# Hybrid stick-breaking and forgetting attention step with routed mixture-of-experts feed-forward

A Trainium2 kernel in raw Bass, and a series of changes to it. Each change is traced through the code, then its result is given.

The kernel processes 256 prompt tokens and 8 single-token samples through query projection, two kinds of attention over 8 heads each, an output projection, a routed expert layer and a final norm. Attention runs 8 turns; each turn handles one head of each kind for the prompt and, interleaved with it, one sample's 16 cached pages, which the sync engine streams through the four-slot rings `kring` and `vring`. The tensor engine works in eight PSUM banks, the scalar and vector engines evacuate and transform them, and gpsimd prepares selectors and issues the gathers. Within a phase, order between engines comes from explicit semaphores, whose wait values in the turn loops grow with the turn number, and `Steps` makes an engine wait for its own earlier instruction. At the end of each of the first three phases `done_with` clears the semaphores in that phase's table, `A`, `S` or `C`.

## The inputs

The reference program's inputs, by name, type and shape:

~~~text
x_prompt: float32 [1, 256, 2048]
x_sample: float32 [8, 1, 2048]
cache_sb_k: float32 [1, 160, 128, 8, 128]
cache_sb_v: float32 [1, 160, 128, 8, 128]
cache_fox_k: float32 [1, 160, 128, 8, 128]
cache_fox_v: float32 [1, 160, 128, 8, 128]
cache_fox_logf: float32 [1, 160, 128, 8]
page_table: int32 [8, 16]
norm_attn_g: float32 [1, 2048]
w_in: float32 [1, 2048, 6152]
b_forget: float32 [1, 8]
g_sb_out: float32 [1, 1024]
g_fox_out: float32 [1, 1024]
w_out: float32 [1, 2048, 2048]
norm_ffn_g: float32 [1, 2048]
w_router_group: float32 [1, 2048, 4]
b_router_group: float32 [1, 4]
w_router_expert: float32 [1, 4, 2048, 8]
b_router_expert: float32 [1, 4, 8]
w_expert_gate: float32 [1, 32, 2048, 256]
w_expert_up: float32 [1, 32, 2048, 256]
w_expert_down: float32 [1, 32, 256, 2048]
norm_final_g: float32 [2048]
~~~

## The kernel

This version passes the check below. Parts that the changes do not touch are left out, as marked.

~~~python
from contextlib import ExitStack
import concourse.bass as bass
from concourse import mybir
F32 = mybir.dt.float32
I32 = mybir.dt.int32
ALU = mybir.AluOpType
ACT = mybir.ActivationFunctionType
AX = mybir.AxisListType.X
P = 128
D = 2048
SEQ = 256
NB = 8
T = SEQ + NB
HD = 128
H = 8
KC = D // P
PAGES = 16
SCALE = HD ** -0.5
EPS = 1e-6
NG = 4
EPG = 8
NE = NG * EPG
FE = D // 8
SLOTS = 64
EXTRA = 8
BLOCKS = NE + EXTRA
PAIRS = BLOCKS // 2
NEG = -1.0e30
TILES = [(0, P), (P, P), (SEQ, NB)]
class Steps:
    def __init__(self, eng, sem):
        self.eng, self.sem, self.base, self.n = eng, sem, 0, 0
    def step(self, ins):
        self.n += 1
        ins.then_inc(self.sem, 1)
        self.eng.wait_ge(self.sem, self.base + self.n)
    def enter(self, i, per_turn):
        self.start = self.base + self.n
        self.base, self.n, self.per_turn = self.start + i * per_turn, 0, per_turn
    def leave(self, turns):
        assert self.n == self.per_turn, f"steps in a turn: {self.n}, not {self.per_turn}"
        self.base, self.n = self.start + turns * self.per_turn, 0
def done_with(nc, sems):
    nc.clear_and_free_semaphores(list(sems.values()))
    nc.all_engine_barrier()
def at(buf, i, lo, hi):
    return buf[:, bass.ds(i, 1), lo:hi].rearrange("p a f -> p (a f)")
def over(ap, n):
    s = list(ap.shape)
    return ap.rearrange("p (a o) -> p a o", o=1).to_broadcast([s[0], s[1], n])
def hybrid_step(nc, a, outs, u_rows, h_rows, y_rows):
    (y_prompt, y_sample, sbk_p, sbv_p, fxk_p, fxv_p, logf_p, sbk_s, sbv_s, fxk_s, fxv_s, logf_s) = outs
    ctx = ExitStack()
    with ctx:
        def sem(name):
            return nc.alloc_semaphore(name=name)
        def sb(name, shape, dt=F32, where=ctx):
            return where.enter_context(nc.sbuf_tensor(name, shape, dt))
        bank = [ctx.enter_context(nc.psum_tensor(f"bank{i}", [P, 512], F32)) for i in range(8)]
# ... lines 60 to 72 left out
        G_ATTN, G_FFN, G_GRP = 0, 16, 32
# ... lines 74 to 84 left out
        FB = sb("FB", [P, NB, H * PAGES], where=bctx)
# ... lines 86 to 100 left out
        LFT = sb("LFT", [P, H * P], where=actx)
        ltot = sb("ltot", [P, H], where=actx)
        totb = sb("totb", [P, H, P], where=actx)
        A = {n: sem("a_" + n) for n in (
# ... lines 105 to 107 left out
        with nc.Block() as block:
            @block.sync
            def _(sp):
                for t, (lo, n) in enumerate(TILES):
                    src = a["x_prompt"][0, lo:lo + n] if t < 2 else a["x_sample"].rearrange("b s d -> (b s) d")
                    sp.dma_start(xrow[0:n, t, :], src).then_inc(A[f"x{t}"], 16)
                for i, (name, r0, r1) in enumerate((("norm_attn_g", 0, 16), ("norm_ffn_g", 16, 32),
                                                    ("g_sb_out", 32, 40), ("g_fox_out", 40, 48))):
                    sp.dma_start(grow[r0:r1, :], a[name][0].rearrange("(c p) -> c p", p=P)).then_inc(A["g_in"], 16)
                for n in range(8):
                    if n >= 4:
                        sp.wait_ge(A["q_done"], 2 * (n - 4) + 2)
                    c0 = (n // 4) * 3 * H * HD + (n % 4) * 256
                    sp.dma_start(wq[:, n % 4, :, :], w_in[:, :, c0:c0 + 256]).then_inc(A[f"w{n % 4}"], 16)
                sp.wait_ge(A["lf"], 1)
                sp.dma_start(logf_p[0, 0].rearrange("(t p) h -> p t h", p=P), lf[:, 0:2, :]).then_inc(A["lst"], 16)
                sp.dma_start(logf_s[0].rearrange("b s h -> (b s) h"), lf[0:NB, 2, :]).then_inc(A["lst"], 16)
                sp.wait_ge(A["lst"], 32)
# ... lines 126 to 156 left out
            def _(act):
                own = Steps(act, A["act"])
                act.dma_start(ptc[:, :], a["pages"].rearrange("a (n o) -> (a n) o", o=1)).then_inc(A["ptc_in"], 16)
                act.dma_start(ptr[:, :], a["pages"]).then_inc(A["pt_in"], 16)
                act.dma_start(wf[:, :, :], w_in[:, :, 6 * H * HD:6 * H * HD + H]).then_inc(A["wf_in"], 16)
                act.dma_start(bf[:, :], a["b_forget"].to_broadcast([P, H])).then_inc(A["bf_in"], 16)
                act.dma_start(wr[:, :, 0:NG], a["w_router_group"][0].rearrange("(c p) g -> p c g", p=P)).then_inc(A["wr_in"], 16)
                for g in range(NG):
                    act.dma_start(wr[:, :, NG + g * EPG:NG + (g + 1) * EPG],
                                  a["w_router_expert"][0, g].rearrange("(c p) e -> p c e", p=P)).then_inc(A["wr_in"], 16)
                act.dma_start(br[:, 0:NG], a["b_router_group"].to_broadcast([P, NG])).then_inc(A["wr_in"], 16)
                act.dma_start(br[:, NG:NG + NE],
                              a["b_router_expert"].rearrange("l g e -> l (g e)").to_broadcast([P, NE])).then_inc(A["wr_in"], 16)
                act.wait_ge(A["tcopy"], KC)
                nc.scalar.activation(sq[:, :], xT[:, :, :].rearrange("p c t -> p (c t)"), ACT.Square).then_inc(A["sq"], 1)
# ... lines 172 to 176 left out
                nc.scalar.activation(fa[:, :], fa[:, :], ACT.Ln, bias=1.0).then_inc(A["fln"], 1)
                with act.Fori(0, 2) as r:
                    for i in range(H):
                        act.wait_ge(A["q_done"], H * r + i + 1)
                        nc.scalar.activation(at(qo, H * r + i, 0, T), bank[i][:, 0:T], ACT.Copy).then_inc(A["q_evac"], 1)
                act.wait_ge(A["wr_in"], 16 * 7)
                act.wait_ge(A["pt_in"], 16)
            @block.tensor
            def _(pe):
                pe.wait_ge(s_const, 1)
                for t in range(3):
                    pe.wait_ge(A[f"x{t}"], 16)
                for c in range(KC):
# ... lines 190 to 203 left out
                    for c in range(KC):
                        mm = pe.matmul(bank[6][0:n, t * H:(t + 1) * H], xn[:, c, lo:lo + n], wf[:, c, :],
                                       start=(c == 0), stop=(c == KC - 1))
                mm.then_inc(A["f"], 1)
                pe.wait_ge(A["fl"], 2)
                with pe.Fori(0, 2) as r:
                    pe.wait_ge(A["q_evac"], H * r)
                    for j in range(4):
                        pe.wait_ge(A[f"w{j}"], 16 * r + 16)
                        for m in range(2):
                            for c in range(KC):
                                mm = pe.matmul(bank[2 * j + m][:, 0:T], wq[:, j, c, m * P:(m + 1) * P], xn[:, c, :],
                                               start=(c == 0), stop=(c == KC - 1))
                            mm.then_inc(A["q_done"], 1)
                pe.wait_ge(A["q_evac"], 2 * H)
                for h in range(2 * H):
                    mm = pe.transpose(bank[h // 4][0:NB, (h % 4) * P:(h % 4 + 1) * P], qo[:, h, SEQ:T], ident[:, :])
                mm.then_inc(A["qr"], 1)
                pe.wait_ge(A["lfg"], 16)
                lv = lfr[:, :].rearrange("n (p h) -> n h p", h=H)
                for h in range(H):
# ... lines 225 to 228 left out
                pe.matmul(bank[6][0:H, P:SEQ], lf[:, 0, :], ones[:, :], start=True, stop=False)
                pe.matmul(bank[6][0:H, P:SEQ], lf[:, 1, :], tri_le[:, :], start=False, stop=True).then_inc(A["ct"], 1)
                pe.wait_ge(A["ltc"], 2)
                pe.wait_ge(A["tot"], 1)
# ... lines 233 to 292 left out
DVE_TURN = 22
ACT_TURN = 4
def attention(nc, a, ident, ones, tri_ge, tri_lt, neg_sb, neg_fx, pick, seg, xn, qo, lf, qrow, cTs, FB, ptr,
# ... lines 296 to 298 left out
    with ctx:
        def sb(name, shape, dt=F32):
            return ctx.enter_context(nc.sbuf_tensor(name, shape, dt))
# ... lines 302 to 323 left out
        Z = sb("Z", [P, 2, H, PAGES])
# ... lines 325 to 334 left out
        PR = sb("PR", [P, 2, PAGES, 32])
        MX = sb("MX", [P, NB, H])
        DEN = sb("DEN", [P, NB, H])
        OF = sb("OF", [P, NB, H])
        QK = sb("QK", [P, H, NB])
        VN = sb("VN", [P, H, NB])
# ... lines 341 to 343 left out
        S = {n: sem("b_" + n) for n in (
# ... lines 345 to 352 left out
        GR = PAGES // 4
# ... lines 354 to 356 left out
        def _(sp):
            def load(kv, page, slot):
                ring, s = (kring, S[f"k{slot}"]) if kv == 0 else (vring, S[f"v{slot}"])
                for g in range(2):
                    sp.dma_start(ring[:, slot, g, :],
                                 caches[kv][g][bass.ds(page, 1)].rearrange("a p f -> (a p) f")).then_inc(s, 16)
            def page_of(i):
                return sp.value_load(ptr[0:1, bass.ds(i, 1)], min_val=0, max_val=n_phys - 1)
            def keys(g, first=False):
                for u in range(4):
                    if not first:
                        sp.wait_ge(S["kused"], 4 * (g - 1) + u + 1)
                    load(0, page_of(4 * g + u), u)
            def both(g, first=False):
                for u in range(4):
                    if not first:
                        sp.wait_ge(S["vused"], 4 * (g - GR - 1) + u + 1)
                    load(1, page_of(4 * (g - GR) + u), u)
                    sp.wait_ge(S["kused"], 4 * (g - 1) + u + 1)
                    load(0, page_of(4 * g + u), u)
            keys(0, first=True)
            with sp.Fori(1, GR) as g:
                keys(g)
            both(GR, first=True)
            with sp.Fori(GR + 1, NB * GR) as g:
                both(g)
            with sp.Fori(NB * GR, (NB + 1) * GR) as g:
                for u in range(4):
                    sp.wait_ge(S["vused"], 4 * (g - GR - 1) + u + 1)
                    load(1, page_of(4 * (g - GR) + u), u)
        @block.gpsimd
        def _(pool):
            own = Steps(pool, S["pool"])
            own.step(pool.memset(PR[:, :, :, :], 0.0))
            pool.memset(sp_h[:, :, :], 0.0).then_inc(S["pad"], 1)
            def select_sample(n, first=False):
                if not first:
                    pool.wait_ge(S["bcast"], n)
                pool.tensor_copy(sel[:, :], ident[0:NB, bass.ds(n, 1)].to_broadcast([NB, P])).then_inc(S["sel"], 1)
            select_sample(0, first=True)
            select_sample(1)
            def turn(b, last):
                pool.wait_ge(S["cm"], b)
                pool.wait_ge(S["fxz"], b)
                pool.tensor_copy(qf[:, :], at(qo, b + H, 0, SEQ)).then_inc(S["qf"], 1)
                own.step(pool.tensor_copy(ecol[:, :], ident[0:H, bass.ds(b, 1)]))
                pool.tensor_tensor(cm[:, :], cTs[:, :], ecol[:, 0:1].to_broadcast([H, SEQ]), ALU.mult).then_inc(S["cm"], 1)
                if not last:
                    select_sample(b + 2)
            with pool.Fori(0, NB - 1) as b:
                own.enter(b, 1)
                turn(b, False)
            own.leave(NB - 1)
            turn(NB - 1, True)
        @block.tensor
        def _(pe):
            def project(i, b):
                pe.wait_ge(S[f"w{i % 2}"], 32 * b + 16 * (i // 2) + 16)
                out = bank[4 + i % 2]
                for c in range(KC):
                    mm = pe.matmul(out[:, 0:T], wkv[:, i % 2, c, :], xn[:, c, :], start=(c == 0), stop=(c == KC - 1))
                mm.then_inc(S[f"proj{i}"], 1)
            def rows(i, src, out, b):
# ... lines 420 to 422 left out
                mm.then_inc(S[f"tr{i}"], 1)
            def values(b, q):
                for u in range(4):
                    t = 4 * q + u
                    pe.wait_ge(S[f"v{u}"], 32 * (4 * b + q + 1))
                    for g in range(2):
                        for half in range(2):
                            mm = pe.matmul(bank[2 * g + half][32 * u:32 * u + 32, :], PR[:, g, t, :],
                                           vring[:, u, g, half * 512:(half + 1) * 512],
                                           start=(t < 4), stop=(t >= PAGES - 4))
                    mm.then_inc(S["vused"], 1)
            def broadcast(n):
                pe.wait_ge(S["sel"], n + 1)
# ... lines 436 to 438 left out
            def weights(n, extract):
# ... lines 440 to 442 left out
                pe.matmul(bank[5][:, 0:P], tri_ge[:, :], sp_h[:, :, 1:PAGES + 1], start=True, stop=False)
                pe.matmul(bank[5][:, 0:P], ones[:, :], run[:, :, 0:PAGES], start=False, stop=True).then_inc(S["C2"], 1)
                pe.wait_ge(S["diag"], n + 1)
                pe.matmul(bank[4][:, P:P + H], ones[0:H, :], diag[:, :], start=True, stop=True).then_inc(S["mb"], 1)
# ... lines 447 to 453 left out
            def outputs(b):
                pe.wait_ge(S["osum"], 4 * b + 4)
                pe.wait_ge(S["sboc"], b + 1)
                for i in range(2 * H):
                    mm = pe.matmul(bank[6][:, i:i + 1], osum[:, i // 4, (i % 4) * P:(i % 4 + 1) * P],
                                   pick[:, i % H:i % H + 1], start=True, stop=True)
                mm.then_inc(S["ext"], 1)
            def prompt_out(row, w, out, done):
                pe.matmul(out[:, 0:SEQ], row[:, 0, :], w[:, 0:SEQ], start=True, stop=False)
                pe.matmul(out[:, P:SEQ], row[:, 1, :], w[:, SEQ:384], start=False, stop=True).then_inc(S[done], 1)
            def turn(b, last):
                pe.wait_ge(S["qb"], 4 * (b + 2))
                project(0, b)
                project(1, b)
                pe.wait_ge(S["w_sb"], b + 1)
                pe.wait_ge(S["w_fx"], b + 1)
                values(b, 0)
                rows(0, kT[0], bank[6], b)
                rows(1, vT[0], bank[7], b)
                pe.wait_ge(S["kv0"], b + 1)
                project(2, b)
                project(3, b)
                pe.wait_ge(S["row0"], b + 1)
                pe.matmul(bank[6][:, 0:SEQ], kT[0][:, 0:P], at(qo, b, 0, SEQ), start=True, stop=True)
                pe.matmul(bank[6][:, SEQ:384], kT[0][:, P:SEQ], at(qo, b, P, SEQ), start=True, stop=True).then_inc(S["sbz"], 1)
                values(b, 1)
                pe.wait_ge(S["row1"], b + 1)
                rows(2, kT[1], bank[7], b)
                rows(3, vT[1], bank[4], b)
                pe.wait_ge(S["kv3"], b + 1)
                pe.wait_ge(S["qf"], b + 1)
                pe.wait_ge(S["cm"], b + 1)
                pe.matmul(bank[5][:, 0:P], qf[:, 0:P], kT[1][:, 0:P], start=True, stop=False)
                pe.matmul(bank[5][:, 0:P], ones[0:H, :], cm[:, 0:P], start=False, stop=True)
                pe.matmul(bank[5][:, P:384], qf[:, P:SEQ], kT[1][:, 0:SEQ], start=True, stop=False)
                pe.matmul(bank[5][:, P:384], ones[0:H, :], cm[:, :], start=False, stop=True).then_inc(S["fxz"], 1)
                pe.wait_ge(S["row2"], b + 1)
                pe.wait_ge(S["sp"], b + 1)
# ... lines 492 to 510 left out
                    pe.wait_ge(S["fxoc"], b + 1)
                    broadcast(b + 2)
            broadcast(0)
            pe.wait_ge(S["qb"], 4)
            weights(0, False)
            broadcast(1)
            with pe.Fori(0, NB - 1) as b:
                turn(b, False)
            turn(NB - 1, True)
            pe.wait_ge(S["own_kv"], 2 * NB)
            pe.matmul(bank[4][:, 0:64], ones[:, :], QK[:, :, :], start=True, stop=True)
            pe.wait_ge(S["lfd"], 1)
            pe.matmul(bank[4][:, 64:128], ones[0:NB, :], dlf[:, :, :], start=True, stop=True).then_inc(S["done1"], 1)
        @block.scalar
        def _(act):
            own = Steps(act, S["act"])
            def load_w(i, b):
                c0 = (1 + i % 2 + 3 * (i // 2)) * H * HD
                src = w_in[:, :, c0:c0 + H * HD].rearrange("p c (h d) -> h p c d", d=HD)
                act.dma_start(wkv[:, i % 2, :, :], src[bass.ds(b, 1)].rearrange("a p c d -> (a p) c d")).then_inc(S[f"w{i % 2}"], 16)
            def copy(out, src, done):
                nc.scalar.activation(out, src, ACT.Copy).then_inc(S[done], 1)
            def softplus_1(out, z):
                own.step(nc.scalar.activation(out, z, ACT.Abs, scale=SCALE))
                own.step(nc.scalar.activation(out, out, ACT.Exp, scale=-1.0))
                return nc.scalar.activation(out, out, ACT.Ln, bias=1.0)
            def store(i, row, out_p, out_s, b):
                act.wait_ge(S[f"row{i}"], b + 1)
                act.dma_start(out_p[0, 0].rearrange("(t p) h d -> h p t d", p=P)[bass.ds(b, 1)].rearrange("a p t d -> (a p) t d"),
                               row[:, 0:2, :]).then_inc(S[f"st{i}"], 16)
                act.dma_start(out_s[0].rearrange("b s h d -> h (b s) d")[bass.ds(b, 1)].rearrange("a b d -> (a b) d"),
                               row[0:NB, 2, :]).then_inc(S[f"st{i}"], 16)
            def sample_softplus(n):
                act.wait_ge(S["kused"], PAGES * (n + 1))
                softplus_1(zs[:, :], Z[:, 0, :, :].rearrange("p h j -> p (h j)")).then_inc(S["ssl"], 1)
            def sample_weights(n):
                for g, src, ready, done in ((1, zx, "zx", "w_fx"), (0, ts, "ts", "w_sb")):
                    act.wait_ge(S[ready], n + 1)
# ... lines 549 to 554 left out
            def turn(b, last):
                act.wait_ge(S["proj0"], b + 1)
                copy(kT[0][:, :], bank[4][:, 0:T], "kv0")
                load_w(2, b)
                act.wait_ge(S["proj1"], b + 1)
                copy(vT[0][:, :], bank[5][:, 0:T], "kv1")
                load_w(3, b)
                act.wait_ge(S["proj2"], b + 1)
                act.wait_ge(S["own_kv"], 2 * b)
                copy(kT[1][:, :], bank[4][:, 0:T], "kv2")
                if not last:
                    load_w(0, b + 1)
                act.wait_ge(S["proj3"], b + 1)
                copy(vT[1][:, :], bank[5][:, 0:T], "kv3")
                if not last:
                    load_w(1, b + 1)
                act.wait_ge(S["sbz"], b + 1)
                softplus_1(stay[:, :], bank[6][:, 0:384]).then_inc(S["sln"], 1)
                act.wait_ge(S["t"], b + 1)
                nc.scalar.activation(att[:, :], att[:, :], ACT.Exp).then_inc(S["at"], 1)
                store(0, krow[0], sbk_p, sbk_s, b)
                store(1, vrow[0], sbv_p, sbv_s, b)
                store(2, krow[1], fxk_p, fxk_s, b)
                store(3, vrow[1], fxv_p, fxv_s, b)
                act.wait_ge(S["zf"], b + 1)
                nc.scalar.activation(pf[:, 0:P], zf[:, 0:P], ACT.Exp, bias=nmax[:, 0:1], accum_out=rsum[:, 0:1]).then_inc(S["fp"], 1)
                nc.scalar.activation(pf[:, P:384], zf[:, P:384], ACT.Exp, bias=nmax[:, 1:2], accum_out=rsum[:, 1:2]).then_inc(S["fp"], 1)
                act.wait_ge(S["sbo"], b + 1)
                copy(at(qo, b, 0, SEQ), bank[6][:, 0:SEQ], "sboc")
                act.wait_ge(S["tp"], b + 1)
                copy(pT[:, :], bank[4][:, 0:384], "pT")
                act.wait_ge(S["fxo"], b + 1)
                act.wait_ge(S["qf"], b + 1)
                copy(at(qo, b + H, 0, SEQ), bank[7][:, 0:SEQ], "fxoc")
                if not last:
                    sample_softplus(b + 1)
                act.wait_ge(S["vused"], PAGES * (b + 1))
                act.wait_ge(S["ext"], b)
                for i in range(4):
                    copy(osum[:, i, :], bank[i][:, :], "osum")
                if not last:
                    sample_weights(b + 1)
                    queries(b + 2)
            load_w(0, 0)
            load_w(1, 0)
            queries(0)
            sample_softplus(0)
            act.wait_ge(S["pad"], 1)
            sample_weights(0)
            act.wait_ge(S["kused"], PAGES)
            queries(1)
            with act.Fori(0, NB - 1) as b:
                own.enter(b, ACT_TURN)
                turn(b, False)
            own.leave(NB - 1)
            turn(NB - 1, True)
            for i in range(4):
                act.wait_ge(S[f"st{i}"], 32 * NB)
            act.wait_ge(S["done2"], 1)
            nc.scalar.activation(ab[:, :, :], ab[:, :, :], ACT.Exp).then_inc(S["done3"], 1)
        @block.vector
        def _(dve):
            own = Steps(dve, S["dve"])
            def score(n, q):
                if q == 0:
                    dve.wait_ge(S["qb"], 4 * (n + 1))
                for u in range(4):
                    dve.wait_ge(S[f"k{u}"], 32 * (4 * n + q + 1))
                    for g in range(2):
                        for h in range(H):
                            k = kring[:, u, g, h * HD:(h + 1) * HD]
                            ins = dve.tensor_tensor_reduce(k, k, qb[:, (g * H + h) * HD:(g * H + h + 1) * HD], 1.0, 0.0,
                                                           ALU.mult, ALU.add, Z[:, g, h, 4 * q + u:4 * q + u + 1])
                    ins.then_inc(S["kused"], 1)
            def by_head(x):
                return x.rearrange("p (h j) -> p h j", j=PAGES)
            z_sb = Z[:, 0, :, :].rearrange("p h j -> p (h j)")
            z_fx = Z[:, 1, :, :].rearrange("p h j -> p (h j)")
            def weights(n, extract):
                dve.wait_ge(S["kused"], PAGES * (n + 1))
                own.step(dve.scalar_tensor_tensor(out=zx[:, :], in0=z_fx, scalar=SCALE,
                                                  in1=FB[:, bass.ds(n, 1), :].rearrange("p a f -> p (a f)"),
                                                  op0=ALU.mult, op1=ALU.add))
                dve.tensor_reduce(mxp[:, :], by_head(zx[:, :]), AX, ALU.max).then_inc(S["mx"], 1)
                own.step(dve.tensor_scalar(zr[:, :], z_sb, SCALE, 0.0, ALU.mult, ALU.max))
                dve.wait_ge(S["ssl"], n + 1)
# ... lines 641 to 645 left out
                own.step(dve.tensor_reduce(m8[:, :], bank[4][0:H, 0:P], AX, ALU.max))
                dve.tensor_scalar(diag[:, :], ident[0:H, 0:H], m8[:, 0:1], None, ALU.mult).then_inc(S["diag"], 1)
                dve.wait_ge(S["C2"], n + 1)
                dve.scalar_tensor_tensor(out=ts[:, :], in0=z_sb, scalar=SCALE, in1=bank[5][:, 0:P],
# ... lines 650 to 653 left out
                dve.tensor_tensor(by_head(zx[:, :]), by_head(zx[:, :]), over(mx, PAGES), ALU.subtract).then_inc(S["zx"], 1)
                dve.wait_ge(S["w_fx"], n + 1)
                dve.tensor_reduce(dsum[:, :], PR[:, 1, :, 0:H].rearrange("p j h -> p h j"), AX, ALU.add).then_inc(S["dsum"], 1)
                if extract:
                    outputs(n - 1)
                dve.wait_ge(S["den"], n + 1)
                dve.tensor_copy(DEN[:, bass.ds(n, 1), :].rearrange("p a h -> p (a h)"), bank[5][:, 256:256 + H]).then_inc(S["denc"], 1)
            def outputs(b):
                dve.wait_ge(S["ext"], b + 1)
                own.step(dve.tensor_copy(qo[:, 0:H, bass.ds(SEQ + b, 1)].rearrange("p h a -> p (h a)"), bank[6][:, 0:H]))
                dve.tensor_copy(OF[:, bass.ds(b, 1), :].rearrange("p a h -> p (a h)"), bank[6][:, H:2 * H]).then_inc(S["extc"], 1)
            def row_copy(i, src, row, b):
                dve.wait_ge(S[f"tr{i}"], b + 1)
                dve.wait_ge(S[f"st{i}"], 32 * b)
                own.step(dve.tensor_copy(row[:, 0:2, :], src[:, 0:SEQ].rearrange("p (t d) -> p t d", d=HD)))
                dve.tensor_copy(row[0:NB, 2, :], src[0:NB, SEQ:384]).then_inc(S[f"row{i}"], 1)
            def turn(b, last):
                def diag_op(buf, mask, op):
                    for lo in (0, SEQ):
                        ins = dve.tensor_tensor(buf[:, lo:lo + P], buf[:, lo:lo + P], mask[:, :], op)
# ... lines 674 to 676 left out
                if not last:
                    score(b + 1, 0)
                row_copy(0, bank[6], krow[0], b)
                row_copy(1, bank[7], vrow[0], b)
                if not last:
                    score(b + 1, 1)
                dve.wait_ge(S["sln"], b + 1)
                own.step(dve.tensor_scalar(pos_z[:, :], bank[6][:, 0:384], SCALE, 0.0, ALU.mult, ALU.max))
                own.step(dve.tensor_tensor(stay[:, :], stay[:, :], pos_z[:, :], ALU.add))
                diag_op(stay, tri_lt, ALU.mult).then_inc(S["sp"], 1)
                row_copy(2, bank[7], krow[1], b)
                row_copy(3, bank[4], vrow[1], b)
                dve.wait_ge(S["kv3"], b + 1)
                dve.tensor_tensor(QK[:, bass.ds(b, 1), :].rearrange("p a n -> p (a n)"), at(qo, b + H, SEQ, T), kT[1][:, SEQ:T],
                                  ALU.mult).then_inc(S["own_kv"], 1)
                dve.tensor_copy(VN[:, bass.ds(b, 1), :].rearrange("p a n -> p (a n)"), vT[1][:, SEQ:T]).then_inc(S["own_kv"], 1)
                if not last:
                    score(b + 1, 2)
# ... lines 695 to 698 left out
                diag_op(att, neg_sb, ALU.add).then_inc(S["t"], 1)
                dve.wait_ge(S["fxz"], b + 1)
                own.step(dve.tensor_scalar(zf[:, :], bank[5][:, 0:384], SCALE, None, ALU.mult))
                own.step(diag_op(zf, neg_fx, ALU.add))
                own.step(dve.tensor_reduce(nmax[:, 0:1], zf[:, 0:P], AX, ALU.max, negate=True))
                dve.tensor_reduce(nmax[:, 1:2], zf[:, P:384], AX, ALU.max, negate=True).then_inc(S["zf"], 1)
                dve.wait_ge(S["fp"], 2 * b + 2)
                own.step(dve.reciprocal(rinv[:, :], rsum[:, :]))
                own.step(dve.tensor_scalar(pf[:, 0:P], pf[:, 0:P], rinv[:, 0:1], None, ALU.mult))
                dve.tensor_scalar(pf[:, P:384], pf[:, P:384], rinv[:, 1:2], None, ALU.mult).then_inc(S["pn"], 1)
                if last:
                    outputs(b)
                else:
                    score(b + 1, 3)
                    weights(b + 1, True)
            dve.wait_ge(S["pad"], 1)
            for q in range(4):
                score(0, q)
            weights(0, False)
            with dve.Fori(0, NB - 1) as b:
                own.enter(b, DVE_TURN)
                turn(b, False)
            own.leave(NB - 1)
            turn(NB - 1, True)
            idh = ident[0:NB, 0:NB].rearrange("b (h n) -> b h n", h=1).to_broadcast([NB, H, NB])
            dve.tensor_tensor(dlf[:, :, :], over(lf[0:NB, 2, :], NB), idh, ALU.mult).then_inc(S["lfd"], 1)
            dve.wait_ge(S["done1"], 1)
            def hb(x):
                return x[:, :].rearrange("p (h b) -> p h b", b=NB)
# ... lines 728 to 748 left out
G_FFN, G_GRP = 16, 32
ROUTE_BIG = 1.0e30
def ffn(nc, ctx, a, ident, ones, tri_lt, gcol, xT, xn, qo, wr, br, bank, sem, y_prompt, y_sample,
        u_rows, h_rows, y_rows):
    def sb(name, shape, dt=F32, where=ctx):
        return where.enter_context(nc.sbuf_tensor(name, shape, dt))
# ... lines 755 to 760 left out
    SLOT = [4, 5, 0, 1, 2, 3]
    FIRST = [3, 3, 3, 3, 1, 1]
    W = [sem(f"w_slot{i}") for i in range(6)]
# ... lines 764 to 817 left out
    C = {n: sem("c_" + n) for n in (
# ... lines 819 to 822 left out
    with nc.Block() as block:
        @block.sync
        def _(sp):
            load_expert(sp, 0, 0)
            load_expert(sp, 1, 0)
            for j in range(8):
                if j >= 4:
                    sp.wait_ge(C["o_done"], 2 * (j - 4) + 2)
                sp.dma_start(ws[:, j % 4, :].rearrange("p (c n) -> p c n", n=256),
                             w_out[:, :, j * 256:(j + 1) * 256]).then_inc(W[j % 4], 16)
            for k in range(2, 6):
                sp.wait_ge(C["o_done"], 2 * (4 + SLOT[k]) + 2)
                load_expert(sp, k, k // 3)
        @block.gpsimd
        def _(pool):
            own = Steps(pool, C["pool"])
            own.step(pool.iota(io32[:, :], [[1, P]], base=0, channel_multiplier=0))
            own.step(pool.tensor_copy(iota[:, :], io32[:, :]))
            own.step(pool.iota(toki[:, :], [[P, 3]], base=0, channel_multiplier=1))
            own.step(pool.tensor_copy(tok[:, :], toki[:, :]))
            own.step(pool.tensor_scalar(valid[:, :], tok[:, :], float(T), None, ALU.is_lt))
            own.step(pool.tensor_scalar(thr[:, :], iota[:, 0:4], float(SLOTS), float(SLOTS), ALU.mult, ALU.add))
            pool.memset(lg[:, :, :], 0.0).then_inc(C["iota"], 1)
        @block.tensor
        def _(pe):
# ... lines 848 to 850 left out
                mm.then_inc(C[done], 1)
            pe.wait_ge(C["sq"], 1)
            column_sums(bank[0][:, 0:T], xn, 0, H, "ss")
            column_sums(bank[1][:, 0:T], xn, H, H, "ss")
            pe.wait_ge(C["on"], 2 * H)
            with pe.Fori(0, 2) as r:
                pe.wait_ge(C["h"], 8 * r)
                for j in range(4):
                    pe.wait_ge(W[j], 16 * r + 16)
                    for m in range(2):
                        for c in range(KC):
                            mm = pe.matmul(bank[2 * j + m][:, 0:T], ws[:, j, c * 256 + m * P:c * 256 + (m + 1) * P],
                                           qo[:, c, :], start=(c == 0), stop=(c == KC - 1))
                        mm.then_inc(C["o_done"], 1)
            pe.wait_ge(C["sq2"], 1)
            column_sums(bank[0][:, 0:T], qo, 0, KC, "ss2")
            pe.wait_ge(C["un"], KC)
            for t, (lo, n) in enumerate(TILES):
                for c in range(KC):
                    mm = pe.matmul(bank[1][0:n, t * 36:(t + 1) * 36], xn[:, c, lo:lo + n], wr[:, c, :],
                                   start=(c == 0), stop=(c == KC - 1))
# ... lines 872 to 900 left out
        def _(act):
            act.wait_ge(C["gg"], 1)
            nc.scalar.activation(xn[:, :, :].rearrange("p c t -> p (c t)"), qo[:, :, :].rearrange("p c t -> p (c t)"),
                                 ACT.Square).then_inc(C["sq"], 1)
            act.wait_ge(C["ms"], 2)
            nc.scalar.activation(rst[:, :, :], rst[:, :, :], ACT.Sqrt).then_inc(C["sqrt"], 1)
            act.wait_ge(C["h"], KC)
            nc.scalar.activation(qo[:, :, :].rearrange("p c t -> p (c t)"), xT[:, :, :].rearrange("p c t -> p (c t)"),
                                 ACT.Square).then_inc(C["sq2"], 1)
            act.wait_ge(C["ms2"], 1)
            nc.scalar.activation(rst[:, 0, :], rst[:, 0, :], ACT.Sqrt).then_inc(C["sqrt2"], 1)
            i = 0
            for dst in (u_rows, h_rows):
                for lo, n in TILES:
                    s = (i // 4) % 2
                    if i >= 8:
                        act.wait_ge(C[f"rst{s}"], 16 * (i // 8))
                    for k in range(4):
                        act.wait_ge(C["rt"], i + 1)
                        nc.scalar.activation(stage[0:n, s, k * 512:(k + 1) * 512], bank[4 + k][0:n, :], ACT.Copy).then_inc(C["rcopy"], 1)
                        i += 1
                    act.wait_ge(C["rcopy"], i)
                    act.dma_start(dst[lo:lo + n, :], stage[0:n, s, :]).then_inc(C[f"rst{s}"], 16)
            act.wait_ge(C["rst0"], 48)
            act.wait_ge(C["rst1"], 48)
            act.wait_ge(C["act"], 1)
            nc.scalar.activation(r2[:, :, :], r2[:, :, :], ACT.Exp).then_inc(C["gg"], 1)
# ... lines 928 to 1046 left out
            own.step(dve.tensor_copy(idx[:, :], bank[0][:, 0:PAIRS + 1]))
    cctx.close()
    done_with(nc, C)
    dctx = ExitStack()
    xg = sb("xg", [P, D], where=dctx)
    xgT = sb("xgT", [P, KC, P], where=dctx)
    gu = [sb(f"gu{k}", [P, 256], where=dctx) for k in range(2)]
    si = [sb(f"si{k}", [P, 2, SLOTS], where=dctx) for k in range(2)]
    hT = [sb(f"hT{k}", [P, 2, SLOTS], where=dctx) for k in range(2)]
    ys = [sb(f"ys{k}", [P, 1024], where=dctx) for k in range(2)]
    E = {n: sem("d_" + n) for n in (
        "xg xgp xgT gu0 gu1 guc0 guc1 t0 t1 si0 si1 h0 h1 y0 y1 yc0 yc1 yst0 yst1").split()}
    yv = y_rows.rearrange("(n s) d -> n s d", s=SLOTS)
    EXP_PAIRS = NE // 2
    with nc.Block() as block:
        @block.sync
        def _(sp):
            def free(k, n):
                sp.wait_ge(E[f"gu{k // 3}"] if k % 3 < 2 else E[f"y{k // 3}"], n)
            with sp.Fori(1, EXP_PAIRS) as n:
                for k in range(6):
                    free(k, n)
                    load_expert(sp, k, 2 * n + k // 3)
            with sp.Fori(EXP_PAIRS, PAIRS) as n:
                for blk_ in range(2):
                    i = (n - EXP_PAIRS) * 2 + blk_
                    e = sp.value_load(extra[0:1, 0, bass.ds(i, 1)], min_val=0, max_val=NE - 1)
                    used = sp.value_load(extra[0:1, 1, bass.ds(i, 1)], min_val=0, max_val=1)
                    for k in range(3 * blk_, 3 * blk_ + 3):
                        free(k, n)
                        load_expert(sp, k, e, used)
        @block.gpsimd
        def _(pool):
            for n in range(PAIRS + 1):
                if n:
                    pool.wait_ge(E["xgp"], 4 * n)
                pool.indirect_dma_start(xg[:, :], None, u_rows,
                                        bass.IndirectOffsetOnAxis(ap=idx[:, n:n + 1], axis=0)).then_inc(E["xg"], 16)
            pool.wait_ge(E["xg"], 16 * (PAIRS + 1))
        @block.tensor
        def _(pe):
            def tokens(n):
                pe.wait_ge(E["xg"], 16 * n + 16)
                xv = xg[:, :].rearrange("s (p c) -> s c p", c=KC)
                for k in range(4):
                    for c in range(4):
                        mm = pe.transpose(bank[4 + k][:, c * P:(c + 1) * P], xv[:, 4 * k + c, :], ident[:, :])
                    mm.then_inc(E["xgp"], 1)
            def gate_up(k, n):
                wg, wu = SLOT[3 * k], SLOT[3 * k + 1]
# ... lines 1097 to 1148 left out
            def store(k, n):
                for half in range(2):
                    act.dma_start(yv[bass.ds(2 * n + k, 1), :, half * 1024:(half + 1) * 1024].rearrange("a s d -> (a s) d"),
                                  ys[k][half * SLOTS:(half + 1) * SLOTS, :]).then_inc(E[f"yst{k}"], 16)
# ... lines 1153 to 1168 left out
        def _(dve):
            with dve.Fori(0, PAIRS) as n:
                for k in range(2):
                    dve.wait_ge(E[f"gu{k}"], n + 1)
                    dve.wait_ge(E[f"t{k}"], n)
                    dve.tensor_copy(gu[k][:, :], bank[2 * k][:, 0:256]).then_inc(E[f"guc{k}"], 1)
                for k in range(2):
                    dve.wait_ge(E[f"si{k}"], n + 1)
                    dve.wait_ge(E[f"y{k}"], n)
                    uv = bank[2 * k + 1][:, 0:256].rearrange("p (j s) -> p j s", j=2)
                    dve.tensor_tensor(hT[k][:, :, :], si[k][:, :, :], uv[:, :, SLOTS:P], ALU.mult).then_inc(E[f"h{k}"], 1)
                dve.wait_ge(E["y0"], n + 1)
                dve.wait_ge(E["yst0"], 32 * n)
                for i in range(2):
                    dve.tensor_copy(ys[0][:, i * 512:(i + 1) * 512], bank[4 + i][:, :]).then_inc(E["yc0"], 1)
    dctx.close()
    wctx.close()
    with ExitStack() as ectx:
# ... lines 1187 to 1192 left out
        F = {n: sem("e_" + n) for n in "gf h0 h1 h2 g00 g01 g10 g11 g20 g21 sum sq ms sqrt out st dve".split()}
        with nc.Block() as block:
            @block.sync
            def _(sp):
                for t, (lo, n) in enumerate(TILES):
                    sp.dma_start(hr[0:n, t, :], h_rows[lo:lo + n, :]).then_inc(F[f"h{t}"], 16)
                sp.dma_start(gf[:, :], a["norm_final_g"].rearrange("(a d) -> a d", a=1).to_broadcast([P, D])).then_inc(F["gf"], 16)
                for t, (lo, n) in enumerate(TILES):
                    sp.wait_ge(F["out"], t + 1)
                    dst = y_prompt[0, lo:lo + n] if t < 2 else y_sample.rearrange("b s d -> (b s) d")
                    sp.dma_start(dst, hr[0:n, t, :]).then_inc(F["st"], 16)
                sp.wait_ge(F["st"], 48)
            @block.gpsimd
            def _(pool):
                for t, (lo, n) in enumerate(TILES):
                    for k in range(2):
                        pool.indirect_dma_start(yr[0:n, t, k, :], None, y_rows,
                                                bass.IndirectOffsetOnAxis(ap=place[0:n, t, k:k + 1], axis=0)).then_inc(F[f"g{t}{k}"], 16)
            @block.scalar
            def _(act):
                for t, (lo, n) in enumerate(TILES):
                    act.wait_ge(F["sum"], t + 1)
                    if t:
                        act.wait_ge(F["sq"], t)
                    nc.scalar.activation(junk[0:n, :], hr[0:n, t, :], ACT.Square, accum_out=ssq[0:n, t:t + 1]).then_inc(F["sq"], 1)
                    act.wait_ge(F["ms"], t + 1)
                    nc.scalar.activation(rms[0:n, t:t + 1], rms[0:n, t:t + 1], ACT.Sqrt).then_inc(F["sqrt"], 1)
            @block.vector
            def _(dve):
                own = Steps(dve, F["dve"])
                dve.wait_ge(F["gf"], 16)
                for t, (lo, n) in enumerate(TILES):
                    dve.wait_ge(F[f"h{t}"], 16)
                    for k in range(2):
                        dve.wait_ge(F[f"g{t}{k}"], 16)
                        ins = dve.scalar_tensor_tensor(out=hr[0:n, t, :], in0=yr[0:n, t, k, :], scalar=gates[0:n, t, k:k + 1],
                                                       in1=hr[0:n, t, :], op0=ALU.mult, op1=ALU.add)
                        if k == 0:
                            own.step(ins)
                        else:
                            ins.then_inc(F["sum"], 1)
                    dve.wait_ge(F["sq"], t + 1)
                    dve.tensor_scalar(rms[0:n, t:t + 1], ssq[0:n, t:t + 1], 1.0 / D, EPS, ALU.mult, ALU.add).then_inc(F["ms"], 1)
                    dve.wait_ge(F["sqrt"], t + 1)
                    own.step(dve.reciprocal(ssq[0:n, t:t + 1], rms[0:n, t:t + 1]))
                    dve.scalar_tensor_tensor(out=hr[0:n, t, :], in0=hr[0:n, t, :], scalar=ssq[0:n, t:t + 1],
                                             in1=gf[0:n, :], op0=ALU.mult, op1=ALU.mult).then_inc(F["out"], 1)
_INS = ["x_prompt", "x_sample", "cache_sb_k", "cache_sb_v", "cache_fox_k", "cache_fox_v", "cache_fox_logf",
# ... lines 1241 to 1243 left out
_KV_P, _KV_S = (1, 1, SEQ, H, HD), (1, NB, 1, H, HD)
_OUTS = [(1, SEQ, D), (NB, 1, D), _KV_P, _KV_P, _KV_P, _KV_P, (1, 1, SEQ, H), _KV_S, _KV_S, _KV_S, _KV_S, (1, NB, 1, H)]
def kernel(**inputs):
# ... lines 1247 to 1253 left out
    for name, x in data.items():
        arrays[f"in_{name}"] = x
        a[name] = nc.dram_tensor(f"in_{name}", x.shape, mybir.dt.from_np(x.dtype), kind="ExternalInput").ap()
    outs = [nc.dram_tensor(f"out_{i}", shape, F32, kind="ExternalOutput").ap() for i, shape in enumerate(_OUTS)]
    u_rows = nc.dram_tensor("u_rows", (T, D), F32).ap()
    h_rows = nc.dram_tensor("h_rows", (T, D), F32).ap()
    y_rows = nc.dram_tensor("y_rows", (BLOCKS * SLOTS, D), F32).ap()
# ... lines 1261 to 1264 left out
~~~

## The check

Each version is built for the chip and then run in the instruction-level simulator with its race detector on. The run must end, and the outputs must be finite and agree with the reference within bounds. A version can fail by a data race (a PSUM bank conflict among them), a semaphore race, a deadlock, NaN or inf, wrong values, a read of memory that it has not written, or a refusal by the build. The simulator fills memory that was never written with NaN and refuses most reads of bytes that still belong to an earlier tile.

## Change 1, to the kernel above

~~~diff
--- before.py
+++ after.py
@@ -207,7 +207,6 @@
                 mm.then_inc(A["f"], 1)
                 pe.wait_ge(A["fl"], 2)
                 with pe.Fori(0, 2) as r:
-                    pe.wait_ge(A["q_evac"], H * r)
                     for j in range(4):
                         pe.wait_ge(A[f"w{j}"], 16 * r + 16)
                         for m in range(2):
@@ -215,7 +214,7 @@
                                 mm = pe.matmul(bank[2 * j + m][:, 0:T], wq[:, j, c, m * P:(m + 1) * P], xn[:, c, :],
                                                start=(c == 0), stop=(c == KC - 1))
                             mm.then_inc(A["q_done"], 1)
-                pe.wait_ge(A["q_evac"], 2 * H)
+                    pe.wait_ge(A["q_evac"], H * r + H)
                 for h in range(2 * H):
                     mm = pe.transpose(bank[h // 4][0:NB, (h % 4) * P:(h % 4 + 1) * P], qo[:, h, SEQ:T], ident[:, :])
                 mm.then_inc(A["qr"], 1)
~~~

The change removes the tensor engine's wait on q_evac at the head of each turn of the projection loop and the one after the loop, and puts a wait for H * r + H at the end of each turn. Two things are to be checked: whether the second turn's matmuls overwrite each bank only after its copy into qo, and whether the transposes start only after all 2 * H copies.

In turn r the tensor engine fills `bank[2 * j + m]` for j from 0 to 3 and m from 0 to 1, so banks 0 to 7, and raises q_done once per bank. The scalar engine waits for `H * r + i + 1`, copies bank[i] into row H * r + i of qo and raises q_evac. The deleted head wait asked for 0 in turn 0 and so held nothing there. The new line at the end of turn 0 asks for 0 + 8 = 8, so all eight copies have finished before turn 1 issues its first matmul. That wait can be met: the copies need q_done 1 to 8, and sync's loads n = 4 to 7 need 2, 4, 6 and 8, all raised earlier in the turn.

At the end of turn 1 the line asks for 8 + 8 = 16, which is 2 * H and the whole count of two turns of eight copies. The transposes come next in the tensor stream, read rows 0 to 15 of qo and write banks 0 to 3. Rows and banks are both settled by then.

Verdict: it passes the check.

Result: the version passed the check.

## Change 2, to the kernel above

~~~diff
--- before.py
+++ after.py
@@ -180,7 +180,6 @@
                         act.wait_ge(A["q_done"], H * r + i + 1)
                         nc.scalar.activation(at(qo, H * r + i, 0, T), bank[i][:, 0:T], ACT.Copy).then_inc(A["q_evac"], 1)
                 act.wait_ge(A["wr_in"], 16 * 7)
-                act.wait_ge(A["pt_in"], 16)
             @block.tensor
             def _(pe):
                 pe.wait_ge(s_const, 1)
@@ -393,6 +392,13 @@
                 if not first:
                     pool.wait_ge(S["bcast"], n)
                 pool.tensor_copy(sel[:, :], ident[0:NB, bass.ds(n, 1)].to_broadcast([NB, P])).then_inc(S["sel"], 1)
+            def store(i, row, out_p, out_s, b):
+                pool.wait_ge(S[f"row{i}"], b + 1)
+                pool.wait_ge(S["pad"], 1)
+                pool.dma_start(out_p[0, 0].rearrange("(t p) h d -> h p t d", p=P)[bass.ds(b, 1)].rearrange("a p t d -> (a p) t d"),
+                               row[:, 0:2, :]).then_inc(S[f"st{i}"], 16)
+                pool.dma_start(out_s[0].rearrange("b s h d -> h (b s) d")[bass.ds(b, 1)].rearrange("a b d -> (a b) d"),
+                               row[0:NB, 2, :]).then_inc(S[f"st{i}"], 16)
             select_sample(0, first=True)
             select_sample(1)
             def turn(b, last):
@@ -400,7 +406,12 @@
                 pool.wait_ge(S["fxz"], b)
                 pool.tensor_copy(qf[:, :], at(qo, b + H, 0, SEQ)).then_inc(S["qf"], 1)
                 own.step(pool.tensor_copy(ecol[:, :], ident[0:H, bass.ds(b, 1)]))
-                pool.tensor_tensor(cm[:, :], cTs[:, :], ecol[:, 0:1].to_broadcast([H, SEQ]), ALU.mult).then_inc(S["cm"], 1)
+                pool.wait_ge(S["pad"], 1)
+                pool.tensor_scalar(cm[:, :], cTs[:, :], ecol[:, 0:1], None, ALU.mult).then_inc(S["cm"], 1)
+                store(0, krow[0], sbk_p, sbk_s, b)
+                store(1, vrow[0], sbv_p, sbv_s, b)
+                store(2, krow[1], fxk_p, fxk_s, b)
+                store(3, vrow[1], fxv_p, fxv_s, b)
                 if not last:
                     select_sample(b + 2)
             with pool.Fori(0, NB - 1) as b:
@@ -408,6 +419,8 @@
                 turn(b, False)
             own.leave(NB - 1)
             turn(NB - 1, True)
+            for i in range(4):
+                pool.wait_ge(S[f"st{i}"], 32 * NB)
         @block.tensor
         def _(pe):
             def project(i, b):
@@ -534,12 +547,6 @@
                 own.step(nc.scalar.activation(out, z, ACT.Abs, scale=SCALE))
                 own.step(nc.scalar.activation(out, out, ACT.Exp, scale=-1.0))
                 return nc.scalar.activation(out, out, ACT.Ln, bias=1.0)
-            def store(i, row, out_p, out_s, b):
-                act.wait_ge(S[f"row{i}"], b + 1)
-                act.dma_start(out_p[0, 0].rearrange("(t p) h d -> h p t d", p=P)[bass.ds(b, 1)].rearrange("a p t d -> (a p) t d"),
-                               row[:, 0:2, :]).then_inc(S[f"st{i}"], 16)
-                act.dma_start(out_s[0].rearrange("b s h d -> h (b s) d")[bass.ds(b, 1)].rearrange("a b d -> (a b) d"),
-                               row[0:NB, 2, :]).then_inc(S[f"st{i}"], 16)
             def sample_softplus(n):
                 act.wait_ge(S["kused"], PAGES * (n + 1))
                 softplus_1(zs[:, :], Z[:, 0, :, :].rearrange("p h j -> p (h j)")).then_inc(S["ssl"], 1)
@@ -572,10 +579,6 @@
                 softplus_1(stay[:, :], bank[6][:, 0:384]).then_inc(S["sln"], 1)
                 act.wait_ge(S["t"], b + 1)
                 nc.scalar.activation(att[:, :], att[:, :], ACT.Exp).then_inc(S["at"], 1)
-                store(0, krow[0], sbk_p, sbk_s, b)
-                store(1, vrow[0], sbv_p, sbv_s, b)
-                store(2, krow[1], fxk_p, fxk_s, b)
-                store(3, vrow[1], fxv_p, fxv_s, b)
                 act.wait_ge(S["zf"], b + 1)
                 nc.scalar.activation(pf[:, 0:P], zf[:, 0:P], ACT.Exp, bias=nmax[:, 0:1], accum_out=rsum[:, 0:1]).then_inc(S["fp"], 1)
                 nc.scalar.activation(pf[:, P:384], zf[:, P:384], ACT.Exp, bias=nmax[:, 1:2], accum_out=rsum[:, 1:2]).then_inc(S["fp"], 1)
@@ -608,8 +611,6 @@
                 turn(b, False)
             own.leave(NB - 1)
             turn(NB - 1, True)
-            for i in range(4):
-                act.wait_ge(S[f"st{i}"], 32 * NB)
             act.wait_ge(S["done2"], 1)
             nc.scalar.activation(ab[:, :, :], ab[:, :, :], ACT.Exp).then_inc(S["done3"], 1)
         @block.vector
@@ -680,8 +681,9 @@
                 row_copy(1, bank[7], vrow[0], b)
                 if not last:
                     score(b + 1, 1)
+                dve.wait_ge(S["sbz"], b + 1)
+                own.step(dve.tensor_scalar(pos_z[:, :], bank[6][:, 0:384], SCALE, 0.0, ALU.mult, ALU.max))
                 dve.wait_ge(S["sln"], b + 1)
-                own.step(dve.tensor_scalar(pos_z[:, :], bank[6][:, 0:384], SCALE, 0.0, ALU.mult, ALU.max))
                 own.step(dve.tensor_tensor(stay[:, :], stay[:, :], pos_z[:, :], ALU.add))
                 diag_op(stay, tri_lt, ALU.mult).then_inc(S["sp"], 1)
                 row_copy(2, bank[7], krow[1], b)
@@ -1050,12 +1052,13 @@
     dctx = ExitStack()
     xg = sb("xg", [P, D], where=dctx)
     xgT = sb("xgT", [P, KC, P], where=dctx)
+    idc = sb("idc", [P, 1], I32, where=dctx)
     gu = [sb(f"gu{k}", [P, 256], where=dctx) for k in range(2)]
     si = [sb(f"si{k}", [P, 2, SLOTS], where=dctx) for k in range(2)]
     hT = [sb(f"hT{k}", [P, 2, SLOTS], where=dctx) for k in range(2)]
     ys = [sb(f"ys{k}", [P, 1024], where=dctx) for k in range(2)]
     E = {n: sem("d_" + n) for n in (
-        "xg xgp xgT gu0 gu1 guc0 guc1 t0 t1 si0 si1 h0 h1 y0 y1 yc0 yc1 yst0 yst1").split()}
+        "xg xgp xgT gu0 gu1 guc0 guc1 t0 t1 si0 si1 h0 h1 y0 y1 yc0 yc1 yst0 yst1 idc").split()}
     yv = y_rows.rearrange("(n s) d -> n s d", s=SLOTS)
     EXP_PAIRS = NE // 2
     with nc.Block() as block:
@@ -1077,11 +1080,16 @@
                         load_expert(sp, k, e, used)
         @block.gpsimd
         def _(pool):
-            for n in range(PAIRS + 1):
-                if n:
-                    pool.wait_ge(E["xgp"], 4 * n)
-                pool.indirect_dma_start(xg[:, :], None, u_rows,
-                                        bass.IndirectOffsetOnAxis(ap=idx[:, n:n + 1], axis=0)).then_inc(E["xg"], 16)
+            def gather(n):
+                pool.tensor_copy(idc[:, :], idx[:, bass.ds(n, 1)]).then_inc(E["idc"], 1)
+                pool.wait_ge(E["idc"], n + 1)
+                pool.wait_ge(E["idc"], 1)
+                pool.indirect_dma_start(xg[:, :], None, u_rows, bass.IndirectOffsetOnAxis(ap=idc[:, 0:1], axis=0)).then_inc(E["xg"], 16)
+            gather(0)
+            with pool.Fori(0, PAIRS) as n:
+                pool.wait_ge(E["xg"], 16 * n + 16)
+                pool.wait_ge(E["xgp"], 4 * n + 4)
+                gather(n + 1)
             pool.wait_ge(E["xg"], 16 * (PAIRS + 1))
         @block.tensor
         def _(pe):
~~~

The change moves the key and value row stores from the scalar queue to gpsimd, drops the scalar wait on pt_in, reads pos_z's source before sln, and turns the token gathers into a loop through idc. Two things are to be checked: whether ptr has fully landed before attention's value_load reads it, and whether gpsimd's waits on row0 to row3 before select_sample form no circular wait.

The load `act.dma_start(ptr[:, :], a["pages"]).then_inc(A["pt_in"], 16)` runs on the scalar queue. The deleted `act.wait_ge(A["pt_in"], 16)` kept the scalar engine in the first block until those 16 arrived. Its stream now ends on `act.wait_ge(A["wr_in"], 16 * 7)`, which counts seven other loads. They were issued after the ptr load, but the Trainium skill, "DMA: Bandwidth & Descriptors", states that completion is not FIFO per issuing engine, so 112 on wr_in is not by itself proof that pt_in's own increment has landed. The phase's semaphores then go to `nc.clear_and_free_semaphores`, and pt_in's increment can land after its clear. That is a semaphore race. The read `sp.value_load(ptr[0:1, bass.ds(i, 1)]` likewise no longer stands behind the wait on pt_in.

The gpsimd waits close no circle. Turn b raises qf and cm before its stores, and the vector engine's row copies of turn b ask of the stores only `32 * b`, those of earlier turns. The tensor engine issues its rows calls of turn b before `broadcast(b + 2)`, which needs the select_sample behind the stores.

A second fault is the pos_z read on sbz alone, beside the scalar read of bank[6]. It lies in attention, behind the clear, so the clear is met first.

Verdict: it fails with a semaphore race.

Result: the version failed with a semaphore race.

~~~text
SemaphoreRace: Pool (I-659) clears semaphore 105:a_pt_in from 16 to 0 but is not ordered after these increments of it, which may then land after it:
  Activation (I-121) (incremented it to 16)
~~~

## Change 3, to the kernel above

~~~diff
--- before.py
+++ after.py
@@ -367,23 +367,21 @@
                     if not first:
                         sp.wait_ge(S["kused"], 4 * (g - 1) + u + 1)
                     load(0, page_of(4 * g + u), u)
-            def both(g, first=False):
+            def values(g, first=False):
                 for u in range(4):
                     if not first:
-                        sp.wait_ge(S["vused"], 4 * (g - GR - 1) + u + 1)
-                    load(1, page_of(4 * (g - GR) + u), u)
-                    sp.wait_ge(S["kused"], 4 * (g - 1) + u + 1)
-                    load(0, page_of(4 * g + u), u)
+                        sp.wait_ge(S["vused"], 4 * (g - 1) + u + 1)
+                    load(1, page_of(4 * g + u), u)
             keys(0, first=True)
             with sp.Fori(1, GR) as g:
                 keys(g)
-            both(GR, first=True)
+            keys(GR)
+            values(0, first=True)
             with sp.Fori(GR + 1, NB * GR) as g:
-                both(g)
-            with sp.Fori(NB * GR, (NB + 1) * GR) as g:
-                for u in range(4):
-                    sp.wait_ge(S["vused"], 4 * (g - GR - 1) + u + 1)
-                    load(1, page_of(4 * (g - GR) + u), u)
+                keys(g)
+                values(g - GR)
+            with sp.Fori((NB - 1) * GR, NB * GR) as g:
+                values(g)
         @block.gpsimd
         def _(pool):
             own = Steps(pool, S["pool"])
~~~

The change makes the sync engine load a group's four key pages and then four value pages, where it alternated them, and renumbers the value groups from zero. Two things are to be checked: whether each vring slot receives the right page only after vused reports its previous page consumed, and whether value loads queued behind four waits on kused leave no cycle among sync, tensor and vector engines.

The new `values(g)` waits for `4 * (g - 1) + u + 1` and loads page `4 * g + u`: the old formulas with g - GR renamed g. Group 0 comes first, groups 1 to 27 come from the loop over 5 to 31, and 28 to 31 follow, so 32 groups load once each. The awaited count includes page u of group g - 1, slot u's previous page, and vused rises on each page's last matmul. The tensor engine's `32 * (4 * b + q + 1)` on v{u} matches two loads of 16 per group.

For b below 7, value group 4b + q stands behind keys(4b + q + 4), whose last wait is kused 16(b + 1) + 4q: score(b + 1, q - 1), or score(b, 3) when q is 0. Key group 4(b + 1) + q stands behind value group 4b + q - 1, which needs group 4b + q - 2 consumed. Each dependency points to groups that sync loads earlier. Program order agrees: values(b, 1) follows the wait on row0, and score(b + 1, 0) precedes `row_copy(0, bank[6], krow[0], b)`. score(b + 1, 1) and score(b + 1, 2) need nothing the tensor engine does behind its wait on sp. No cycle closes.

Verdict: it passes the check.

Result: the version passed the check.
